# A change to a kernel

A Trainium2 kernel in Tile. Each change is traced through the code before it is run; then its result is given, and at the end why.

## The inputs

From the reference program:

~~~python
D_MODEL = 2048
BATCH = 1
SEQ = 512
DEPTH = 1
CHUNK = 64
N_META = 16
Q_BLOCK = 128
N_BRANCH = 2
BRANCH_WIDTH = D_MODEL // 2
HD_A = 128
H_A = BRANCH_WIDTH // HD_A
KV_A = H_A // 2
ROT_A = HD_A // 4
H_IDX = D_MODEL // 128
D_IDX = 64
ROT_IDX = D_IDX // 4
TOPK_MAX = 256
DK_B = 128
H_B = BRANCH_WIDTH // DK_B
DV_B = BRANCH_WIDTH // H_B
ROPE_THETA = 500000.0
EPS = 1e-6
SPLIT_SIZES = (H_A * HD_A, KV_A * HD_A, KV_A * HD_A, BRANCH_WIDTH,
               H_IDX * D_IDX, D_IDX, H_IDX,
               H_B * DK_B, H_B * DK_B, H_B * DV_B, BRANCH_WIDTH,
               N_BRANCH * D_MODEL)
N_IN = sum(SPLIT_SIZES)
kernel_name = "hybrid_dsa_hgrn2_gated_merge"
_drawn_inputs = setup_inputs
def setup_inputs(seed: int = 0) -> dict:
    key = jax.random.key(seed)
    ks = jax.random.split(key, 12)
    f32 = jnp.float32
    D = D_MODEL
    return {
        "x": jax.random.normal(ks[0], (BATCH, SEQ, D), f32),
        "meta_tokens": jax.random.normal(ks[1], (N_META, D), f32),
        "hgrn_lb_logits": 0.1 * jax.random.normal(ks[2], (DEPTH + 1, H_B * DK_B), f32),
        "norm_g": 1.0 + 0.02 * jax.random.normal(ks[3], (DEPTH, D), f32),
        "w_in": jax.random.normal(ks[4], (DEPTH, D, N_IN), f32) * D ** -0.5,
        "q_norm_g": 1.0 + 0.02 * jax.random.normal(ks[5], (DEPTH, HD_A), f32),
        "k_norm_g": 1.0 + 0.02 * jax.random.normal(ks[6], (DEPTH, HD_A), f32),
        "idx_k_norm_g": 1.0 + 0.02 * jax.random.normal(ks[7], (DEPTH, D_IDX), f32),
        "hgrn_out_norm_g": 1.0 + 0.02 * jax.random.normal(ks[8], (DEPTH, DV_B), f32),
        "w_branch": jax.random.normal(ks[9], (DEPTH, N_BRANCH, BRANCH_WIDTH, D), f32) * BRANCH_WIDTH ** -0.5,
        "w_out": jax.random.normal(ks[10], (DEPTH, D, D), f32) * D ** -0.5,
    }
def setup_inputs(seed=0):
    import zlib
    import numpy as np
    out = dict(_drawn_inputs(seed))
    spreads = {}
    factors = {'meta_tokens': 2.792,
     'hgrn_lb_logits': 8.0,
     'norm_g': 5.187,
     'q_norm_g': 8.0,
     'k_norm_g': 8.0,
     'idx_k_norm_g': 8.0,
     'hgrn_out_norm_g': 8.0}
    for name, (base, spread) in spreads.items():
        noise = np.random.default_rng([zlib.crc32(name.encode()), seed]).standard_normal(out[name].shape)
        drawn = base * np.exp(spread * noise) if base else spread * noise
        out[name] = __import__('jax').numpy.asarray(drawn.astype(out[name].dtype))
    for name, factor in factors.items():
        out[name] = (out[name] * factor).astype(out[name].dtype)
    return out
~~~

## The kernel

This version passes the check below. Parts that the changes do not touch are left out, as marked.

~~~python
from contextlib import ExitStack
import numpy as np
import concourse.bass as bass
import concourse.tile as tile
from concourse import mybir
from concourse._compat import with_exitstack
F32 = mybir.dt.float32
F32R = mybir.dt.float32r
BF16 = mybir.dt.bfloat16
U8 = mybir.dt.uint8
AF = mybir.ActivationFunctionType
OP = mybir.AluOpType
AX = mybir.AxisListType.X
D = 2048
NT = 512
NM = 16
T = NT + NM
KT = D // 128
EPS = 1e-6
TOPK = 128
NEG = -3.4e38
BIAS = -1e30
C_QA, C_KA, C_VA, C_ZA, C_QI, C_KI, C_QB, C_FB, C_IB, C_ZB, C_G = (
    0, 1024, 1536, 2048, 3072, 4096, 4176, 5200, 6224, 7248, 8272)
N_IN = 12368
LEVELS = (1, 2, 4, 8, 16, 32, 64)
KQ = (144, 272, 400, 528)
WAIT = object()
FIRST = ((0, 2), ("m", 2), (0, 1), ("m", 1), (1, 3), (0, 1), ("m", 1), (1, 1))
NEXT = {(0, 0): (1,), (0, 2): (0, "m", 1), (0, 5): (0, "m", 1), (0, 6): (2,), (0, 7): (2,), (0, 8): (3,),
        (0, 9): (2, 3), (0, 10): (2, 3), (0, 11): (3,), (0, 13): (3,), (0, 15): (2, 3), (1, 2): (2, 3),
        (1, 6): (2,)}
SPLITS = {(0, 3): 2, (0, 4): 3, (1, 9): 4, (1, 12): 5}
LAT = 180.0
ROOM = 2
SAME = {"pe": 0.0, "act": 60.0, "dve": 125.0, "pool": 60.0}
MARGIN = 300.0
NSLOT = 69
NZ = 4
class Core:
    def __init__(self, nc):
        self.nc = nc
        self.clk = {"pe": 0.0, "act": 0.0, "dve": 0.0, "pool": 0.0}
        self.wr = {}
        self.ac = {}
    def at(self, eng, cost, outs, ins):
        t = self.clk[eng]
        for a in ins:
# ... lines 49 to 66 left out
    def n(ap):
        r = 1
        for s in ap.shape[1:]:
            r *= s
        return r
    def mm(self, out, lhsT, rhs, start, stop, loose=False):
        n = self.n(rhs)
        if rhs.dtype == F32R:
            c = max(108.0, n * 0.4167 + 2.7)
        else:
            c = max(1.63 * lhsT.shape[1], n * 1.667)
        if loose:
            self.nc.tensor.matmul(out, lhsT, rhs, start=start, stop=stop, skip_group_check=True)
        else:
            self.nc.tensor.matmul(out, lhsT, rhs, start=start, stop=stop)
        return self.at("pe", c, [out], [lhsT, rhs])
    def tr(self, out, in_, ident):
        self.nc.tensor.transpose(out, in_, ident)
        return self.at("pe", 107.0, [out], [in_])
    def act(self, out, in_, f, **kw):
        self.nc.scalar.activation(out, in_, f, **kw)
        outs = [out] + ([kw["accum_out"]] if "accum_out" in kw else [])
        ins = [in_] + [v for v in kw.values() if not isinstance(v, (int, float)) and v is not kw.get("accum_out")]
        return self.at("act", 60 + 0.833 * self.n(in_), outs, ins)
    def tt(self, out, a, b, op):
        self.nc.vector.tensor_tensor(out, a, b, op=op)
        return self.at("dve", 65 + 1.042 * self.n(out), [out], [a, b])
    def ptt(self, out, a, b, op):
        self.nc.gpsimd.tensor_tensor(out, a, b, op=op)
        c = 160 * self.n(out) + 300 if op == OP.pow else 120 + 2.2 * self.n(out)
        return self.at("pool", c, [out], [a, b])
    def dma_add(self, out, a):
        self.nc.gpsimd.dma_start(out, a, accum_op=OP.add)
        return self.at("pool", 4000.0, [out], [out, a])
    def ts(self, out, a, s1, s2, op0, op1=None):
        if op1 is None:
            self.nc.vector.tensor_scalar(out, a, s1, None, op0=op0)
        else:
            self.nc.vector.tensor_scalar(out, a, s1, s2, op0=op0, op1=op1)
        ins = [a] + [s for s in (s1, s2) if s is not None and not isinstance(s, (int, float))]
        return self.at("dve", 65 + 0.53 * self.n(out), [out], ins)
    def stt(self, out, a, s, b, op0, op1):
        self.nc.vector.scalar_tensor_tensor(out, a, s, b, op0=op0, op1=op1)
        ins = [a, b] + ([] if isinstance(s, (int, float)) else [s])
        return self.at("dve", 80 + 1.042 * self.n(out), [out], ins)
    def red(self, out, a, op=OP.add):
        self.nc.vector.tensor_reduce(out, a, axis=AX, op=op)
        return self.at("dve", 65 + 1.042 * self.n(a), [out], [a])
    def dve(self, outs, ins, n, f):
        f(self.nc.vector)
        return self.at("dve", 75 + 1.042 * n, outs, ins)
    def pool(self, outs, ins, n, f):
        f(self.nc.gpsimd)
        return self.at("pool", 100 + 2 * n, outs, ins)
class Slots:
    def __init__(self, core, pool, tags, shape, space):
        self.core, self.pool, self.shape = core, pool, shape
        self.free = list(tags)
        self.last = {t: (0.0, "pe") for t in tags}
        self.tag = {}
        self.k = 0
        self.peak = 0
        self.total = len(tags)
    def get(self, name, dt=F32):
        assert self.free, "out of " + name
        t = min(self.free, key=lambda x: self.last[x][0])
        self.free.remove(t)
        self.peak = max(self.peak, self.total - len(self.free))
        self.k += 1
        a = self.pool.tile(self.shape, dt, name=f"{name}_{self.k}", tag=t)
        nm = a.tensor.name
        self.tag[nm] = t
        self.core.ac[nm] = self.last[t]
        return a
    def put(self, *aps):
        for a in aps:
            nm = a.tensor.name
            t = self.tag.pop(nm)
            self.last[t] = self.core.ac.get(nm, (0.0, "pe"))
            self.free.append(t)
    def add(self, tags):
        self.free += tags
        self.total += len(tags)
        for t in tags:
            self.last[t] = (self.core.clk["pe"], "pe")
@with_exitstack
def hybrid_kernel(ctx, tc, x, meta, vecs, w_in, rows, w_branch, w_out,
# ... lines 154 to 156 left out
    cp = ctx.enter_context(tc.tile_pool(name="consts", bufs=1))
    wp = ctx.enter_context(tc.tile_pool(name="weights", bufs=1))
    sp = ctx.enter_context(tc.tile_pool(name="slots", bufs=1))
    pp = ctx.enter_context(tc.tile_pool(name="psum", bufs=1, space=bass.MemoryType.PSUM))
    E = Core(nc)
    S = Slots(E, sp, [f"s{i}" for i in range(NSLOT)], [128, T], None)
# ... lines 163 to 166 left out
        def __init__(self, gen, prio):
            self.gen, self.prio, self.t, self.done = gen, prio, 0.0, False
        def step(self):
            try:
                r = next(self.gen)
            except StopIteration:
                self.done = True
                tasks.remove(self)
                return True
            if r is WAIT:
                return False
            self.t = r or 0.0
            return True
    def spawn(gen, prio=1):
        t = Task(gen, prio)
        i = len(tasks)
        while i and tasks[i - 1].prio > prio:
            i -= 1
        tasks.insert(i, t)
        return t
    def pump(limit=3000.0):
        moved = True
        while moved:
            moved = False
            for t in list(tasks):
                now = E.clk["pe"]
                lim = limit if t.prio < 5 else 1200.0
                if t.t + MARGIN <= now and E.clk["dve"] < now + lim and E.clk["act"] < now + limit:
                    if not t.done and t.step():
                        moved = True
                        break
    def finish(t):
        while not t.done:
            pump(1e9)
            if t.done:
                break
            nxt = [u for u in tasks if u.t > E.clk["pe"]]
            if nxt:
                E.clk["pe"] = max(E.clk["pe"], min(u.t for u in nxt))
            else:
                assert any(u.step() for u in list(tasks)), "stuck"
    need = [2]
    def bank(name):
        while len(B1.free) <= need[0]:
            yield WAIT
        return B1.get(name)
    def pair(name, keep=0):
        while len(B2.free) <= keep:
            yield WAIT
        return B2.get(name)
    def slots(name, n=1, dt=F32):
        return [S.get(name, dt) for _ in range(n)]
    def slot(name, dt=F32):
        return S.get(name, dt)
    X = {}
    blocks = [("m", NM, 0)] + [(b, 128, NM + 128 * b) for b in range(4)]
    def load_x(b, q):
        X[b] = slots("x", 4)
        for c in range(4):
            q.dma_start(X[b][c][:, :512], x[0, 128 * b:128 * b + 128, 512 * c:512 * c + 512])
    mhalf = cp.tile([128, 8], F32, name="mhalf")
    E.dve([mhalf], [], 8, lambda v: v.memset(mhalf, -0.5))
    warm = cp.tile([128, 1], F32, name="warm")
    E.act(warm, mhalf[:, 0:1], AF.Square)
    load_x(0, nc.sync)
    ident = cp.tile([128, 128], F32, name="ident")
# ... lines 233 to 237 left out
    for c in range(2):
        s = wp.tile([128, 1024], F32, name=f"xm{c}", tag=f"wh{c}")
# ... lines 240 to 244 left out
    RB = tabs[0][:, 320:512]
    tabI = tabs[1][:, 0:160].rearrange("p (b d) -> p b d", b=5)
    wi = tabs[1][:, 160:224].rearrange("p (b d) -> p b d", b=4)
    masks = cp.tile([128, 7 * 256 + 512], U8, name="masks")
    def load_consts():
        nc.sync.dma_start(RB, rows.to_broadcast([128, 192]))
        nc.sync.dma_start(tabI, tab_i)
        nc.sync.dma_start(CQ[:, :512], tab_q[:, :512])
        nc.sync.dma_start(SQ[:, :512], tab_q[:, 512:])
        nc.sync.dma_start(tabA, tab_a)
    def make_masks():
        mf = slot("mf")
        nc.sync.dma_start(mf[:, :448], masks_d)
        yield E.clk["pe"] + 3000.0
        for i in range(7):
            yield E.dve([masks], [mf], 256, lambda v: v.tensor_copy(
                masks[:, 256 * i:256 * i + 256].rearrange("p (c n) -> p c n", c=4),
                mf[:, None, 64 * i:64 * i + 64].to_broadcast([128, 4, 64])))
        yield E.dve([masks], [ident], 512, lambda v: v.tensor_copy(
            masks[:, 1792:2304].rearrange("p (c n) -> p c n", c=4), ident[:, None, :].to_broadcast([128, 4, 128])))
        S.put(mf)
    w_in2 = w_in[0]
# ... lines 267 to 269 left out
        def __init__(self, kind, c0, nc_, meta=False, mv=None, kts=KT, done=None, req=None, n=0, pre=None):
            self.kind, self.c0, self.ncols, self.meta, self.kts = kind, c0, nc_, meta, kts
            self.done, self.req, self.n, self.pre = done, req, n, pre
            self.mv = mv
            step = 8
            self.chunks = []
            for k0 in range(0, kts, step):
                ch = {"job": self, "k0": k0, "nk": step, "c0": c0, "ncols": nc_, "i": len(stream)}
                stream.append(ch)
                self.chunks.append(ch)
                ch["prep"] = len(preps_)
                preps_.append(ch)
# ... lines 282 to 297 left out
    NRAW = 6
    NWS = 3
    def load_chunk(ch):
        j, i = ch["job"], ch["i"]
        r = wp.tile([128, 1024], F32, name=f"raw{i}", tag=f"raw{i % NRAW}")
        nk, k0, c0, nc_ = ch["nk"], ch["k0"], ch["c0"], ch["ncols"]
        src = {"br": w_branch[0, j.n], "out": w_out[0]}.get(j.kind, w_in2)
        v = r[:, :nk * nc_].rearrange("p (k n) -> p k n", k=nk)
        s = src[128 * k0:128 * (k0 + nk), c0:c0 + nc_].rearrange("(k p) n -> p k n", p=128)
        nc.sync.dma_start(v, s)
        ch["raw"] = r
    def load_upto(i):
        while state["dma"] <= min(i, len(stream) - 1):
            load_chunk(stream[state["dma"]])
            state["dma"] += 1
    def split_upto(i):
        while state["split"] <= min(i, len(preps_) - 1):
            k = state["split"]
            ch = preps_[k]
            if "pair" in ch:
                prep_op(k, ch)
            else:
                split_chunk(k, ch)
            state["split"] += 1
    def hi_lo(k, src, m):
        h = wp.tile([128, 1024], F32R, name=f"wh{k}", tag=f"wh{k % NWS}")
        l = wp.tile([128, 1024], F32R, name=f"wl{k}", tag=f"wl{k % NWS}")
        E.act(h[:, :m], src, AF.Copy)
        (E.ptt if k < 6 else E.tt)(l[:, :m], src, h[:, :m].bitcast(F32), OP.subtract)
        return h, l
# ... lines 328 to 346 left out
    def sum_1(pr):
        if not hasattr(pr, "s1"):
            load_upto(pr.raw["22"]["i"])
            pr.s1 = wp.tile([128, 1024], F32, name=f"sum1_{pr.raw['11']['i']}", tag="s1")
            E.tt(pr.s1, pr.raw["21"]["raw"], pr.raw["22"]["raw"], OP.add)
    def sum_2(pr):
        if not hasattr(pr, "s2"):
            pr.s2 = wp.tile([128, 1024], F32, name=f"sum2_{pr.raw['11']['i']}", tag="s2")
            E.tt(pr.s2, pr.s1, pr.raw["11"]["raw"], OP.add)
    def sum_3(pr):
        if not hasattr(pr, "s3"):
            pr.s3 = pr.raw["21"]["raw"]
            E.dma_add(pr.s3, pr.raw["11"]["raw"])
    def sum_4(pr):
        if not hasattr(pr, "s4"):
            pr.s4 = pr.raw["12"]["raw"]
            E.dma_add(pr.s4, pr.s2)
# ... lines 364 to 381 left out
    cvec = cp.tile([128, 35], F32, name="cvec")
    MT = cp.tile([128, 256], F32, name="MT")
    lbt = cp.tile([128, 8, 4], F32, name="lbt")
    gq1 = cp.tile([128, 2], F32, name="gq1")
    tabQ = cp.tile([128, 4, 64], F32, name="tabQ")
    tabK = cp.tile([128, 5, 64], F32, name="tabK")
    def consts():
# ... lines 389 to 394 left out
        E.tt(lbt[:, :, 3], lbt[:, :, 1], lbt[:, :, 2], OP.add)
        E.dve([lbt], [lbt], 8, lambda v: v.reciprocal(lbt[:, :, 3], lbt[:, :, 3]))
        E.tt(lbt[:, :, 0], lbt[:, :, 1], lbt[:, :, 3], OP.mult)
        yield E.ts(lbt[:, :, 1], lbt[:, :, 0], -1.0, 1.0, OP.mult, OP.add)
        E.dve([gq1], [cvec], 2, lambda v: v.tensor_copy(gq1, cvec[:, 32:34]))
        E.dve([gq1], [], 2, lambda v: v.memset(gq1[0:32, :], 1.0))
        for t, o, nb in ((tabQ, 64, 4), (tabK, 128, 5)):
            E.tt(t[:, :, 0:32], tabA[:, :nb, 0:32], RB[:, None, o:o + 32].to_broadcast([128, nb, 32]), OP.mult)
# ... lines 403 to 405 left out
    st = {b: cp.tile([128, 8], F32, name=f"st{b}") for b, _, _ in blocks}
    junk = slots("junk", 2)
    def norm_x(b):
        p = NM if b == "m" else 128
        for c in range(4):
            xs, ac = X[b][c][:p, :512], st[b][:p, c:c + 1]
            if c % 2:
                E.dve([junk[c % 2], st[b]], [xs], 512, lambda v: v.scalar_tensor_tensor(
                    junk[c % 2][:p, :512], xs, 1.0, xs, op0=OP.mult, op1=OP.mult, accum_out=ac))
            else:
# ... lines 416 to 427 left out
    def halves(a):
        return a[:, :528].rearrange("p (a b) -> p a b", a=2)
    def tok(b):
        o = 128 * b + (8 if b < 2 else 16)
        return slice(o, o + 128)
# ... lines 433 to 437 left out
        pb = B1.get("px")
# ... lines 439 to 474 left out
    CQ, SQ = slot("cq"), slot("sq")
    def ki_task(kw):
        pb = yield from pair("pki")
# ... lines 478 to 514 left out
        pb = yield from pair("pki")
# ... lines 516 to 529 left out
    def idx_task(j, xq):
        a, b = slot("qpx"), slot("qxc")
        n = 512
        mask = [(i + 8 if i < 8 else (i - 8 if i < 16 else i)) for i in range(32)]
        E.dve([a], [xq], n, lambda v: v.stream_shuffle(a[:, :n], xq[:, :n], mask))
        E.tt(b[:, :n], xq[:, :n], CQ[:, :n], OP.mult)
        E.tt(a[:, :n], a[:, :n], SQ[:, :n], OP.mult)
# ... lines 537 to 550 left out
        for i in range(2):
            hd = 2 * j + i
            for qt in range(4):
                kq = KQ[qt]
                lq = st_[i][:, 128 * qt:128 * qt + 128]
                if kq > 512:
                    pb = yield from pair("psc")
                    for c in range(2):
                        E.mm(pb[:, c, :264], lq, kkH[:, 264 * c:264 * c + 264], True, False)
                        e = E.mm(pb[:, c, :264], lq, kkL[:, 264 * c:264 * c + 264], False, True)
                    v = pb[:, :, :264]
                else:
                    pb = yield from bank("psc")
                    E.mm(pb[:, :kq], lq, kkH[:, :kq], True, False)
                    e = E.mm(pb[:, :kq], lq, kkL[:, :kq], False, True)
                    v = pb[:, :kq]
                yield e
# ... lines 568 to 585 left out
    def topk_done():
        return len(topk_tasks) == 4 and all(t.done for t in topk_tasks)
    bias = [cp.tile([128, k], BF16, name=f"bias{k}") for k in KQ]
    def topk_task(qt):
# ... lines 590 to 592 left out
        sc = score[qt][:, :kq]
        E.dve([sc], [], 64, lambda v: v.memset(sc[0:64, kq - 64:kq], NEG))
        ws = slot("tk")
        w = ws[:, :kq]
        m8 = cp.tile([128, 8], F32, name=f"m8_{qt}")
        src = sc
        for r in range(TOPK // 8):
            E.dve([m8], [src], kq, lambda v: v.max(m8, src))
            e = E.dve([w], [src, m8], kq, lambda v: v.match_replace(w, m8, src, NEG))
            src = w
            yield e
# ... lines 604 to 609 left out
    KM, VX = MT[:, 0:64], MT[:, 64:128]
    vxd = tc.dram_tile([128, 64], F32, name="vxd")
    stored = set()
    def dram(name, w):
        return tc.dram_tile([128, w], F32, name=name)
# ... lines 615 to 618 left out
    def room(n, keep=4):
        while len(S.free) < n + keep:
            yield WAIT
    def keep_out(moves, tiles, e, key):
        yield e
        for dst, src in moves:
            nc.sync.dma_start(dst, src if src.dtype == F32 else src.bitcast(F32))
        S.put(*tiles)
        stored.add(key)
    def back_T(y, p, pbv):
        for b in range(4):
            e = E.tr(pbv[:, p * b:p * b + p], y[:p, 128 * b:128 * b + 128], ident[:p, :p])
        return e
    def split_T(dst, pbv, gcol, dl, c0, n):
        E.act(dst[:, c0:c0 + n], pbv, AF.Copy, scale=gq1[:, gcol:gcol + 1])
        return E.stt(dl[:, c0:c0 + n], pbv, gq1[:, gcol:gcol + 1], dst[:, c0:c0 + n].bitcast(F32),
                     OP.mult, OP.subtract)
    def ka_task(g, xk):
        yield from room(2)
        pb = yield from bank("pka")
# ... lines 639 to 646 left out
        pb = yield from bank("pka")
# ... lines 648 to 677 left out
        pb = yield from bank("pva")
# ... lines 679 to 708 left out
        e = E.tt(vS[64:80, :512], pm[:16], vS[0:16, :512].bitcast(F32), OP.subtract)
        B1.put(pm)
        yield e
    zad = [tc.dram_tile([128, 512], F32, name=f"zad{h}") for h in range(8)]
    yd = [tc.dram_tile([128, 512], F32, name=f"yd{h}") for h in range(8)]
    def spill(dst, s, e, key=None):
        yield e
        nc.sync.dma_start(dst, s[:, :512])
        S.put(s)
        if key:
            y_out.add(key)
    y_out = set()
    small = [cp.tile([128, 16], F32, name=f"small{i}") for i in range(2)]
    SC = 128.0 ** -0.5
    def q_task(h, xq):
        yield from room(2)
        pb = yield from bank("pqa")
        for b in range(4):
            e = E.tr(pb[:, 128 * b:128 * b + 128], xq[:, 128 * b:128 * b + 128], ident)
        S.put(xq)
        yield e
        y, e = yield from norm_rope(pb.rearrange("p (b d) -> p b d", b=4), 128, 4, tabQ, "qa")
        B1.put(pb)
        yield e
        yield from room(2)
        pb = yield from bank("pqa")
        e = back_T(y, 128, pb)
        yield e
        qH, qL = slot("qH", F32R), slot("qL", F32R)
        e = split_T(qH, pb, 0, qL, 0, 512)
        S.put(y)
        B1.put(pb)
        spawn(keep_out([(qd_[h][0], qH[:, :512]), (qd_[h][1], qL[:, :512])], (qH, qL), e, ("q", h)), 0)
    att = {}
    def att_task(h):
        g = h // 2
        while not vx3 or h and att.get(h - 1, 0) < 1 or not topk_done():
            yield WAIT
        yield from room(2 if g in kTH else 6, 6)
        if g not in kTH:
            for d, src, n in ((kTH, kd_[g][0], T), (kTL, kd_[g][1], T), (vH, vd_[g][0], 512), (vL, vd_[g][1], 512)):
                d[g] = slot("kv", F32R)
                nc.sync.dma_start(d[g][:, :n].bitcast(F32), src)
        qH, qL = slot("qH", F32R), slot("qL", F32R)
        for i, t in enumerate((qH, qL)):
            nc.sync.dma_start(t[:, :512].bitcast(F32), qd_[h][i])
        yield E.clk["pe"] + 7000.0
        while h and att[h - 1] < 2 or len(S.free) < 8:
            yield WAIT
        sm = small[h % 2]
        ps, pbs, vs = {}, {}, {}
        for qt in (3, 2, 1, 0):
            kq = KQ[qt]
            sl = slice(128 * qt, 128 * qt + 128)
            if kq > 512:
                pb = yield from pair("plg")
                parts = [(pb[:, c, :264], slice(264 * c, 264 * c + 264)) for c in range(2)]
                vs[qt] = pb[:, :, :264]
            else:
                if qt:
                    pb = yield from bank("plg")
                vs[qt] = pb[:, :kq] if qt else pb[:, KQ[1]:KQ[1] + kq]
                parts = [(vs[qt], slice(0, kq))]
            pbs[qt] = pb
            for o, ks in parts:
                E.mm(o, qH[:, sl], kTH[g][:, ks], True, False)
                E.mm(o, qH[:, sl], kTL[g][:, ks], False, False)
                e = E.mm(o, qL[:, sl], kTH[g][:, ks], False, True)
            if qt == 3:
                e3 = e
        S.put(qH, qL)
        att[h] = 1
        yield e3
        col = lambda qt, i: sm[:, 4 * qt + i:4 * qt + i + 1]
        for qt in (3, 2, 1, 0):
            kq = KQ[qt]
            xs = ps[qt] = slot("lg")
            f2 = (lambda a: a.rearrange("p (a b) -> p a b", a=2)) if kq > 512 else (lambda a: a)
            E.dve([xs, sm], [pbs[qt], bias[qt]], kq, lambda vv: vv.tensor_tensor_reduce(
                f2(xs[:, :kq]), vs[qt], f2(bias[qt][:, :]), SC, NEG, OP.add, OP.max, col(qt, 0)))
            if qt != 1:
                (B2 if kq > 512 else B1).put(pbs[qt])
        allc = lambda i: sm.rearrange("p (q i) -> p q i", i=4)[:, :, i]
        E.ts(allc(1), allc(0), -1.0, None, OP.mult)
        for qt in (3, 2, 1, 0):
            xs = ps[qt][:, :KQ[qt]]
            e = E.act(xs, xs, AF.Exp, bias=col(qt, 1), accum_out=col(qt, 2))
        yield e
        E.dve([sm], [sm], 4, lambda vv: vv.reciprocal(allc(3), allc(2)))
        for qt in (3, 2, 1, 0):
            xs = ps[qt][:, :KQ[qt]]
            e = E.act(xs, xs, AF.Copy, scale=col(qt, 3))
        att[h] = 2
        pv_tasks.append(spawn(pv_task(h, ps, e), 1))
    pv_tasks = []
    def pv_task(h, ps, e):
        g = h // 2
        gs = slice(128 * g, 128 * g + 128)
        for t in pv_tasks[:h]:
            while not t.done:
                yield WAIT
        yield e
        vS, pS, v3 = vx3
        po = yield from bank("pov")
        z = None
        def turn(b):
            q0 = max(b, 0)
            kp = 128 if b >= 0 else 16
            ks = slice(16 + 128 * b, 144 + 128 * b) if b >= 0 else slice(0, 16)
            pb = yield from bank("ppt")
            for qt in range(q0, 4):
                e = E.tr(pb[:kp, 128 * (qt - q0):128 * (qt - q0) + 128], ps[qt][:, ks], ident)
            if b >= 0 and b < 3:
                S.put(ps[b])
            if b == 2:
                S.put(ps[3])
            return pb, e
        pb, e = yield from turn(3)
        yield e
        for b in (3, -1, 0, 1, 2):
            n = 512 - 128 * max(b, 0)
            kp = 128 if b >= 0 else 16
            if b == 3:
                tH, tL = slot("pT"), None
                e = E.act(tH[:, :n], pb[:, :n], AF.Copy)
            elif b < 0:
                E.act(pS[0:16, :n], pb[:16, :n], AF.Copy)
                E.act(pS[64:80, :n], pb[:16, :n], AF.Copy)
                e = E.tt(pS[32:48, :n], pb[:16, :n], pS[0:16, :n].bitcast(F32), OP.subtract)
            else:
                tH, tL = slot("pTH", F32R), slot("pTL", F32R)
                E.act(tH[:, :n], pb[:, :n], AF.Copy)
                e = E.tt(tL[:, :n], pb[:, :n], tH[:, :n].bitcast(F32), OP.subtract)
            B1.put(pb)
            if b == 3:
                z = slot("za")
                nc.sync.dma_start(z[:, :512], zad[h])
            if b != 2:
                pb, e2 = yield from turn(0 if b == -1 else (-1 if b == 3 else b + 1))
            yield e
            o = po[:, 512 - n:]
            if b == 3:
                E.mm(o, v3[:, gs], tH[:, :n], True, False, loose=True)
                S.put(tH)
            elif b < 0:
                E.mm(o, vS[:96, gs], pS[:96, :n], False, False, loose=True)
            else:
                wh, wl = vH[g][:, 128 * b:128 * b + 128], vL[g][:, 128 * b:128 * b + 128]
                E.mm(o, wh, tH[:, :n], False, False, loose=True)
                E.mm(o, wh, tL[:, :n], False, False, loose=True)
                e = E.mm(o, wl, tH[:, :n], False, b == 2, loose=True)
                S.put(tH, tL)
        yield e
        e = E.tt(z[:, :512], po, z[:, :512], OP.mult)
        B1.put(po)
        if h % 2 == 1:
            S.put(kTH[g], kTL[g], vH[g], vL[g])
        if h == 7:
            S.put(*vx3)
        yield e
        yH[0, h], yL[0, h] = slot("yH", F32R), slot("yL", F32R)
        E.act(yH[0, h][:, :512], z[:, :512], AF.Copy)
        e = E.tt(yL[0, h][:, :512], z[:, :512], yH[0, h][:, :512].bitcast(F32), OP.subtract)
        S.put(z)
        yield e
    hg = {}
    on_tasks = []
    AT = []
    zd = [tc.dram_tile([128, 512], F32, name=f"zd{h}") for h in range(8)]
    VM = [cp.tile([128, 16], F32, name=f"VM{i}") for i in range(2)]
    LB = []
    def lb_task():
        LB.append((yield from pair("phl")))
        E.dve([LB[0]], [], 512, lambda v: v.memset(LB[0][:, 0], 0.0))
    def hgrn_task(h, prev):
        while prev and not prev.done:
            yield WAIT
        while not all(i in hg[h] for i in ("q", "k", "v")):
            yield WAIT
        yield hg[h]["t"]
        q, f, k, vx = (hg[h][i] for i in ("q", "f", "k", "v"))
        while not LB:
            yield WAIT
        while len(S.free) < 3:
            yield WAIT
        at = AT[0]
        mt, vt = MT, slot("vt")
        pm = LB[0][:, 1, :]
        pb = yield from bank("phv")
        E.tr(pm[:16, :128], VM[h % 2], ident)
        for c in range(4):
            e = E.tr(pb[:, 128 * c:128 * c + 128], vx[:, tok(c)], ident)
        S.put(vx)
        qa = slot("QA")
        yield max(e, E.tt(qa[:, :512], q[:, :512], f[:, 16:528], OP.mult))
        E.act(vt[:, :512], pb, AF.Copy)
        E.act(mt[:16, 0:128], pm[:16, :128], AF.Copy)
        B1.put(pb)
        pb = yield from bank("phd")
        for c in range(4):
            e = E.mm(pb[:, 128 * c:128 * c + 128], k[:, 16 + 128 * c:144 + 128 * c], q[:, 128 * c:128 * c + 128],
                     True, True)
        yield e
        E.dve([at], [pb], 512, lambda v: v.copy_predicated(at[:, :512], masks[:, 1792:2304], pb))
        B1.put(pb)
        S.put(q)
        tt_ = slot("TT")
        tcur, toff = f, 0
        nxt = 0
        for li, m in enumerate(LEVELS):
            pb = LB[0][:, 0, 256 * (li % 2):256 * (li % 2) + 256]
            qv = qa[:, :512].rearrange("p (b w m) -> p b w m", w=2, m=m)
            w = max(2 * m, 32)
            nr = w // (2 * m)
            ns = min(w, 64) if m == 64 else 32
            for c in range(4):
                for j in range(128 // w):
                    e = E.mm(pb[w * j:w * j + ns, 64 * c + w // 2 * j:64 * c + w // 2 * (j + 1)],
                             k[:, 16 + 128 * c + w * j:16 + 128 * c + w * j + ns],
                             qv[:, (128 * c + w * j) // (2 * m):(128 * c + w * j) // (2 * m) + nr, 1, :], True, True)
            yield e
            E.dve([at], [pb], 256, lambda v: v.copy_predicated(
                at[:, :512].rearrange("p (b w m) -> p b w m", w=2, m=m)[:, :, 1, :],
                masks[:, 256 * li:256 * li + 256].rearrange("p (b m) -> p b m", m=m),
                pb.rearrange("p (b m) -> p b m", m=m)))
            if m < 16:
                kv = k[:, :528]
                n = 528 // m
                roff = 16 // m
            else:
                kv = k[:, 16:528]
                n = 512 // m
                roff = 0
                if m == 16:
                    toff += 1
            tv = tcur[:, toff:toff + n].rearrange("p (b w) -> p b w", w=2)
            tr_ = tcur[:, toff + roff:toff + roff + 512 // m].rearrange("p (b w) -> p b w", w=2)
            kv = kv.rearrange("p (b w m) -> p b w m", w=2, m=m)
            E.tt(kv[:, :, 0, :], kv[:, :, 0, :], tv[:, :, 1:2].to_broadcast([128, n // 2, m]), OP.mult)
            e = E.tt(qv[:, :, 1, :], qv[:, :, 1, :], tr_[:, :, 0:1].to_broadcast([128, 256 // m, m]), OP.mult)
            e = E.tt(tt_[:, nxt:nxt + n // 2], tv[:, :, 0], tv[:, :, 1], OP.mult)
            tcur, toff = tt_, nxt
            nxt += n // 2
            if li == 0:
                S.put(f)
            yield e
        pb = yield from bank("phk")
        E.tr(pm[:16, 128:256], k[:, 0:16], ident)
        for c in range(3):
            e = E.tr(pb[:, 128 * c:128 * c + 128], k[:, 16 + 128 * c:144 + 128 * c], ident)
        S.put(k)
        yield e
        kd = slot("kd")
        E.act(mt[:16, 128:256], pm[:16, 128:256], AF.Copy)
        e = E.act(kd[:, :384], pb[:, :384], AF.Copy)
        B1.put(pb)
        yield e
        while not S.free or "z" not in hg[h]:
            yield WAIT
        z = slot("hz")
        nc.scalar.dma_start(z[:, :512], zd[h])
        pb = yield from bank("phs")
        E.mm(pb[:, 0:128], mt[:, 128:256], mt[:, 0:128], True, True)
        for c in range(3):
            e = E.mm(pb[:, 128 * c + 128:128 * c + 256], kd[:, 128 * c:128 * c + 128],
                     vt[:, 128 * c:128 * c + 128], True, True)
        S.put(kd)
        yield e
        ss = slot("S")
        E.act(ss[:, 0:128], pb[:, 0:128], AF.Copy)
        for c in range(3):
            e = E.stt(ss[:, 128 * c + 128:128 * c + 256], ss[:, 128 * c:128 * c + 128],
                      tt_[:, toff + c:toff + c + 1], pb[:, 128 * c + 128:128 * c + 256], OP.mult, OP.add)
        B1.put(pb)
        S.put(tt_)
        yield e
        po = yield from bank("pho")
        for c in range(4):
            cs = slice(128 * c, 128 * c + 128)
            E.mm(po[:, cs], at[:, cs], vt[:, cs], True, False)
            e = E.mm(po[:, cs], qa[:, cs], ss[:, cs], False, True)
        S.put(vt, qa, ss)
        yield e
        sq, on = slot("hsq"), slot("on")
        sv = sq[:, :512].rearrange("p (b d) -> p b d", b=4)
        pv = po.rearrange("p (b d) -> p b d", b=4)
        r = sq[:, 512:528]
        E.act(sv, pv, AF.Square)
        E.red(r[:, 0:4], sv)
        E.ts(r[:, 4:8], r[:, 0:4], 1.0 / 128, EPS, OP.mult, OP.add)
        e = E.ptt(r[:, 8:12], r[:, 4:8], mhalf[:, 0:4], OP.pow)
        yield e
        e = E.tt(on[:, :512].rearrange("p (b d) -> p b d", b=4), pv, r[:, 8:12, None].to_broadcast([128, 4, 128]),
                 OP.mult)
        S.put(sq)
        B1.put(po)
        if h == 7:
            S.put(at)
            B2.put(LB[0])
        yield e
        on_tasks.append(spawn(gate_task(h, on, z), 1))
    def gate_task(h, on, z):
        pb = yield from bank("pht")
        for c in range(4):
            e = E.tr(pb[:, 128 * c:128 * c + 128], on[:, 128 * c:128 * c + 128], ident)
        S.put(on)
        yield e
        e = E.stt(z[:, :512], pb, cvec[:, 34:35], z[:, :512], OP.mult, OP.mult)
        B1.put(pb)
        spawn(spill(yd[h], z, e, ('y', h)), 0)
        yield e
    def silu_mul(b, name):
        s = slot(name)
        E.act(s[:, :512], b, AF.Sigmoid)
        E.tt(s[:, :512], b, s[:, :512], OP.mult)
        B1.put(b)
        return s
    def copy_pair(b, name):
        s = slot(name)
        for i in range(2):
            E.act(s[:, 16 + 256 * i:272 + 256 * i], b[i][:, 8:264], AF.Copy)
            E.act(s[:, 8 * i:8 * i + 8], b[i][:, 0:8], AF.Copy)
        B1.put(*b)
        return s
    def d_kiwi(b):
        s = slot("kw")
        E.act(s[:80, 16:272], b[:80, 0, 8:264], AF.Copy)
        E.act(s[:80, 0:8], b[:80, 0, 0:8], AF.Copy)
        E.act(s[:80, 8:16], b[:80, 0, 264:272], AF.Copy)
        E.act(s[:80, 272:528], b[:80, 1, :256], AF.Copy)
        B2.put(b)
        spawn(ki_task(s), 0)
    def d_qi(j):
        def f(b):
            s = slot("xqi")
            E.act(s[:, :512], b, AF.Copy)
            B1.put(b)
            spawn(idx_task(j, s), 1)
        return f
    def d_za(h):
        def f(g):
            s, e = silu(g, "zs")
            spawn(spill(zad[h], s, e), 0)
        return f
    hg_tasks = []
    def meta8(t):
        return t.rearrange("p (a b) -> p a b", a=2)
    def d_ka(g):
        def f(x):
            E.act(meta8(KM[:, 16 * g:16 * g + 16]), halves(x)[:, :, 0:8], AF.Copy)
            spawn(ka_task(g, x), 1)
        return f
    def d_va(g):
        def f(x):
            E.act(meta8(VX[:, 16 * g:16 * g + 16]), halves(x)[:, :, 0:8], AF.Copy)
            spawn(va_task(g, x), 1)
        return f
    def d_qa(h):
        return lambda x: spawn(q_task(h, x), 1)
    def silu(g, name):
        s = main_slot(name)
        E.act(s[:, :512], g[:, :512], AF.Sigmoid)
        e = E.tt(s[:, :512], g[:, :512], s[:, :512], OP.mult)
        S.put(g)
        return s, e
    def d_qb(h):
        def f(g):
            hg.setdefault(h, {})["q"] = silu(g, "hq")[0]
        return f
    def d_fb(h):
        def f(g):
            s = slot("hf")
            E.act(s[:, 16:528].rearrange("p (a b) -> p a b", a=2), halves(g)[:, :, 8:264], AF.Sigmoid)
            E.act(s[:, 0:16].rearrange("p (a b) -> p a b", a=2), halves(g)[:, :, 0:8], AF.Sigmoid)
            S.put(g)
            E.ts(s[:, :528], s[:, :528], lbt[:, h, 1:2], lbt[:, h, 0:1], OP.mult, OP.add)
            k = slot("hk")
            hg[h]["t"] = E.ts(k[:, :528], s[:, :528], -1.0, 1.0, OP.mult, OP.add)
            hg[h]["f"], hg[h]["k"] = s, k
            if h == 0:
                assert len(stored) == 17
                AT.append(slot("attn"))
                spawn(lb_task(), 1)
                E.pool([MT], [], 128, lambda v: v.memset(MT, 0.0))
                E.pool([AT[0]], [], T // 2, lambda v: v.memset(AT[0], 0.0))
            hg_tasks.append(spawn(hgrn_task(h, hg_tasks[-1] if hg_tasks else None), 1))
        return f
    def d_ib(h):
        def f(g):
            E.act(VM[h % 2].rearrange("p (a b) -> p a b", a=2), halves(g)[:, :, 0:8], AF.Copy)
            hg[h]["v"] = g
        return f
    def d_zb(h):
        def f(b):
            s = silu_mul(b, "hz")
            hg.setdefault(h, {})["z"] = 1
            spawn(spill(zd[h], s, E.clk["dve"] + LAT), 0)
        return f
    def d_zp(h):
        def f(g):
            s, e = silu(g, "hz")
            hg.setdefault(h, {})["z"] = 1
            spawn(spill(zd[h], s, e), 0)
        return f
    TB = {}
# ... lines 1114 to 1141 left out
    def place_t3(k0):
        for k in range(k0, k0 + 4):
            h, l = TB[k]["t3"]
            E.act(h, TB[k]["t3f"], AF.Copy)
            E.tt(l, TB[k]["t3f"], h.bitcast(F32), OP.subtract)
            if k % 2:
                S.put(TB[k]["t3s"])
    SEVEN = (("11", "11", "x", 0), ("s2", "t2", "y", 0), ("12", "21", "x", 1), ("s3", "t3", "y", 1),
             ("s1", "t1", "z", 0), ("22", "t4", "w", 0), ("s4", "22", "z", 1))
    def main_slot(name):
        while not S.free:
            pump(1e9)
            if not S.free:
                E.clk["pe"] += 200
                assert E.clk["pe"] < 4e6, "no slot for " + name
        return slot(name)
    def run_pair(pr, nxt, late, last):
        w = pr.w
        bk, W, V = {}, slice(0, w), slice(w, 2 * w)
        for i, (wn, tn, bn, on_) in enumerate(SEVEN):
# ... lines 1162 to 1166 left out
            for k in range(8):
                th, tl = (t[:, 264 - w:264] for t in TB[k][tn])
                st_ = k == 0 and not on_
                E.mm(b, op["h"][k], th, st_, False, loose=True)
                E.mm(b, op["h"][k], tl, False, False, loose=True)
                E.mm(b, op["l"][k], th, False, k == 7, loose=True)
                pump()
            if i == 0:
# ... lines 1175 to 1229 left out
    def quarter(t, c, i, j):
        return t[0, 256 * j:256 * j + 256, c + 256 * i:c + 256 * i + 256].rearrange("(b p) n -> p b n", p=128)
    def load_xq(c):
        for i in range(2):
            for j in range(2):
                q = XQ[c, i, j] = slot("xq")
                nc.scalar.dma_start(q[:, :512].rearrange("p (b n) -> p b n", b=2), quarter(x, c, i, j))
    def store_q(c, i, j):
        q = XQ[c, i, j]
        nc.sync.dma_start(quarter(out, c, i, j), q[:, :512].rearrange("p (b n) -> p b n", b=2))
        S.put(q)
    def run_out(pr, nxt):
# ... lines 1242 to 1251 left out
        for i, (wn, tn, _, _) in enumerate(SEVEN):
# ... lines 1253 to 1257 left out
            for tb, kk in [(tb, kk) for tb in range(2) for kk in range(4)] if ends else \
# ... lines 1259 to 1261 left out
                a, z = r == kk == tb == 0, r == 1 and kk == 3
                E.mm(o, th, op["h"][kk], a, False, loose=True)
                E.mm(o, th, op["l"][kk], False, False, loose=True)
                E.mm(o, tl, op["h"][kk], False, z, loose=True)
                if ends and kk == 3:
                    hv = slice(256 * tb, 256 * tb + 256)
# ... lines 1268 to 1309 left out
    def load_gates(n, p):
        if (n, p) == (0, 7):
            g = slots("gate", 2)
        else:
            g = wp.tile([128, 1024], F32, name=f"g{n}_{p}", tag=("s2", "s1")[p % 2])
            g = [g[:, 0:512], g[:, 512:1024]]
        for i in range(2):
            nc.sync.dma_start(g[i][:, :512], gd[n][p + 8 * i])
            gate[n, p + 8 * i] = g[i]
    merged, TM = {}, {}
    yH, yL = {}, {}
    def load_y(a, b):
        yr = slots("yr", b - a)
        for h in range(a, b):
            nc.scalar.dma_start(yr[h - a][:, :512], yd[h])
        return yr
    def split_y(src, n):
        for h in range(8):
            yH[n, h], yL[n, h] = slot("yH", F32R), slot("yL", F32R)
            E.act(yH[n, h][:, :512], src[h][:, :512], AF.Copy)
            e = E.tt(yL[n, h][:, :512], src[h][:, :512], yH[n, h][:, :512].bitcast(F32), OP.subtract)
            S.put(src[h])
            yield e
# ... lines 1333 to 1377 left out
    def d_gate(n, j, c0):
        def f(g):
            E.act(g[:, c0:512], g[:, c0:512], AF.Sigmoid)
            nc.sync.dma_start(gd[n][j], g[:, :512])
            S.put(g)
        return f
    t_task = []
    def pre_t():
        t_task.extend(spawn(tops_task(i), 2) for i in range(2))
    def req_br(n, p):
        def f():
            if p == 0:
                if n:
                    load_gates(1, 0)
                else:
                    while len(pv_tasks) < 8 or not all(t.done for t in pv_tasks):
                        pump(1e9)
                        E.clk["pe"] += 200
            if p < 7:
                load_gates(n, p + 1)
            elif n == 1:
                load_gates(0, 0)
# ... lines 1400 to 1406 left out
    def two(a, b, **kw):
        jobs.append(Pair("pair", a[0], b[0], 0, 8, 8, 128, done=(a[1], b[1]), **kw))
    Q, Z, A, QA = ([(c + 128 * h, d(h)) for h in range(8)] for c, d in
                   ((C_QB, d_qb), (C_ZB, d_zp), (C_ZA, d_za), (C_QA, d_qa)))
    gates = [(n, j) for n in (1, 0) for j in range(0, 16, 2)]
    def gate_pair():
        n, j = gates.pop(0)
        c = C_G + D * n + 128 * j
        two((c, d_gate(n, j, 256)), (c + 128, d_gate(n, j + 1, 0)), f=AF.Sigmoid)
# ... lines 1416 to 1442 left out
    def mm3(o, ch, kk, kt, mh, ml, a, z):
        E.mm(o, ch["h"][kk], mh, a, False)
        E.mm(o, ch["h"][kk], ml, False, False)
        E.mm(o, ch["l"][kk], mh, False, z)
    stream[1], stream[2] = stream[2], stream[1]
    preps_[1], preps_[2] = preps_[2], preps_[1]
# ... lines 1449 to 1452 left out
    pb = B1.get("pc")
# ... lines 1454 to 1462 left out
    def step(b, n=1):
        for _ in range(n):
            next(gens[b], None)
# ... lines 1466 to 1474 left out
    def prep_next():
        p = next(preps, None)
        if p:
            prep(*p)
# ... lines 1479 to 1500 left out
    for k in E.clk:
        E.clk[k] = max(E.clk[k], E.clk["pe"]) + (2500.0 if k in ("dve", "act") else 0.0)
    npair, late = 0, []
    first_out = min(i for i, j in enumerate(jobs) if j.kind == "out")
# ... lines 1505 to 1552 left out
_INS = ["x", "meta", "vecs", "w_in", "rows", "w_branch", "w_out",
        "ident", "tab_q", "tab_a", "tab_i", "masks"]
_OUTS = [((1, 512, 2048), "float32")]
def _rope(rot):
    pos = np.arange(T, dtype=np.float32)
    inv = np.power(np.float32(500000.0), -np.arange(0, rot, 2, dtype=np.float32) / np.float32(rot)).astype(np.float32)
    ang = pos[:, None] * inv[None, :]
    return np.cos(ang).astype(np.float32), np.sin(ang).astype(np.float32)
def _tok(a):
    r = np.zeros((128, 5, a.shape[1]), np.float32)
    r[:, :4] = a[NM:].reshape(4, 128, -1).transpose(1, 0, 2)
    r[:NM, 4] = a[:NM]
    return r
def _shape_consts():
# ... lines 1567 to 1572 left out
    tab_q = np.concatenate([np.tile(c64, (2, 1))[:, NM:], np.tile(s64, (2, 1))[:, NM:]], 1)
    s = np.arange(128)[:, None]
    parts = []
    for m in LEVELS:
        i = np.arange(64)[None, :]
        p = i // m
        mk = (s >= 2 * p * m) & (s < (2 * p + 1) * m)
        parts.append(mk)
    masks = np.concatenate(parts, 1).astype(np.float32)
    return {"ident": np.eye(128, dtype=np.float32), "tab_q": np.ascontiguousarray(tab_q),
            "tab_a": tab_a, "tab_i": tab_i, "masks": masks}
def kernel(**inputs):
    import concourse.bacc as _bacc
# ... lines 1586 to 1591 left out
    data = {
        "x": c(i["x"]), "meta": c(i["meta_tokens"]), "w_in": c(i["w_in"]),
        "w_branch": c(i["w_branch"]), "w_out": c(i["w_out"]),
        "vecs": c(np.concatenate([i["norm_g"].reshape(16, 128), i["hgrn_lb_logits"].reshape(16, 128), i["q_norm_g"], i["k_norm_g"],
                                  i["hgrn_out_norm_g"]], 0)),
        "rows": c(np.concatenate([i["idx_k_norm_g"][0], qg[:32], swap(qg), kg[:32], swap(kg)])[None]),
# ... lines 1598 to 1601 left out
    for name in _INS:
        a = data[name]
        arrays[f"in_{name}_dram"] = a
        args.append(nc.dram_tensor(f"in_{name}_dram", a.shape, mybir.dt.from_np(a.dtype), kind="ExternalInput").ap())
    for k, (shape, dtype) in enumerate(_OUTS):
        dt = mybir.dt.from_np(np.dtype(dtype))
        args.append(nc.dram_tensor(f"out_{k}_dram", shape, dt, kind="ExternalOutput").ap())
# ... lines 1609 to 1613 left out
~~~

## The check

Each version is built for the chip and then run in the instruction-level simulator with its race detector on. The run must end, and the outputs must be finite and agree with the reference within bounds. A version can fail by a data race, a semaphore race, a deadlock, NaN or inf, wrong values, a read of memory that it has not written, or a refusal by the build. The simulator fills memory that was never written with NaN and refuses most reads of bytes that still belong to an earlier tile. Tile gives a tile its slot at its first write; tiles of one tag take their slots in the order in which the code first writes them, while other ready work may be reordered; a deadlock over slots is found when the kernel is built.

## Change 1, to the kernel above

~~~diff
--- before.py
+++ after.py
@@ -906,8 +906,9 @@
         B1.put(pb)
         pb = yield from bank("phd")
         for c in range(4):
-            e = E.mm(pb[:, 128 * c:128 * c + 128], k[:, 16 + 128 * c:144 + 128 * c], q[:, 128 * c:128 * c + 128],
-                     True, True)
+            for j in range(0, 128, 32):
+                o = 128 * c + j
+                e = E.mm(pb[j:j + 32, o:o + 32], k[:, 16 + o:48 + o], q[:, o:o + 32], True, True)
         yield e
         E.dve([at], [pb], 512, lambda v: v.copy_predicated(at[:, :512], masks[:, 1792:2304], pb))
         B1.put(pb)
~~~

### Trace

1. The diff has one hunk, in `hgrn_task`.
   - Before: four matmuls, one per 128-column chunk c, each with `k[:, 16 + 128*c : 144 + 128*c]` stationary (128 columns) and q's chunk moving. Each wrote `pb[:, 128*c:128*c+128]`, all 128 partitions.
   - After: sixteen matmuls with o = 128c + j for j in 0, 32, 64, 96. Each writes `pb[j:j + 32, o:o + 32]` from `k[:, 16 + o:48 + o]` and `q[:, o:o + 32]`.
   - Buffers: the PSUM tile "phd" from `B1`, and SBUF tiles k and q. No tag, pool, semaphore or slot count changes.

2. Indices.
   - First trip, c=0 j=0: o=0, k columns 16..47, q columns 0..31, out rows 0..31, columns 0..31.
   - Middle trip, c=1 j=64: o=192, k columns 208..239, q columns 192..223, out rows 64..95, columns 192..223.
   - Last trip, c=3 j=96: o=480, k columns 496..527, q columns 480..511, out rows 96..127, columns 480..511.
   - k is 528 wide (`k[:, :528]`) and q 512, so nothing leaves its tile. k and q for a given token are 16 apart, so entry (s, s) is still k·q of that token. Every diagonal entry of each 128x128 chunk is computed.

3. Is a 32-row output at partition 96 legal? The Trainium skill's TensorE page puts column tiles at output partitions 0/32/64/96, and M=32 with K=128 fits. The level loop already writes `pb[w * j:w * j + ns, ...]` with w=32, ns=32, which is this form. The output is fp32 in one bank. Closed.

4. Can `True, True` on sixteen matmuls in one bank damage a neighbour? By the skill's PSUM page, first_mm clears bits over the bank and the quadrants written, not data. Each matmul is a complete group and nothing accumulates afterwards, so earlier blocks keep their data. All sixteen use K=128, all rows of the array, so they are not different row tiles meeting in a bank. Closed.

5. What does the reader take? `E.dve([at], [pb], 512, lambda v: v.copy_predicated(at[:, :512], masks[:, 1792:2304], pb))` passes the whole tile pb: 128 partitions x 512 columns. Per partition the matmuls wrote only 32 columns in each of four chunks, 128 of 512. For partition 0 those are columns 0..31, 128..159, 256..287 and 384..415. Columns 32..127 of partition 0, among others, are written by no matmul of this tile. In all, 48 of the 64 blocks of 32x32 are unwritten.

6. Does the mask save the read? masks 1792..2303 is `ident[:, None, :]` broadcast over four chunks, so only entry (s, s) is selected, and those entries are inside the written blocks. The values stored into `at` would therefore be right. The mask decides what is stored, however; the data operand is still an access pattern over all of pb, streamed element by element. The instruction reads the unwritten bytes as an operand.

7. Does anyone else fill those bytes under this tile? pb comes from `pb = yield from bank("phd")`, which ends in `B1.get(name)`; `Slots.get` makes a new `self.pool.tile(...)` on a recycled tag. Between that get and the copy, only the sixteen matmuls touch pb. No memset or copy precedes the read. Just before it, "phv" went back with `B1.put(pb)`, and other tasks cycle these banks too, so the unwritten blocks hold either an earlier tile's data or never-written memory.

8. How do the level matmuls, which also write only blocks, avoid this? Their target is `LB[0][:, 0, ...]`, and `lb_task` runs `E.dve([LB[0]], [], 512, lambda v: v.memset(LB[0][:, 0], 0.0))` over the whole half beforehand, on that same long-lived tile. Every later predicated read there finds bytes written under its own tile. The "phd" bank has no counterpart.

9. Ordering: the DVE copy depends on all sixteen matmuls through pb, and Tile makes the semaphores from tile accesses. `B1.put(pb)` still follows the read, and `S.put(q)` follows the last use. `e` is the last matmul's estimate. No race or cycle appears. The left-out lines do not touch this pb.

10. Forecast: diagonal values, legality and ordering hold, but the first `copy_predicated` of head 0 reads three quarters of a fresh PSUM tile that this tile never wrote. It does so on every schedule. The check refuses most reads of bytes that still belong to an earlier tile, and that comes before any output is compared. The remaining doubt is whether masked-off elements count as read; the full operand pattern says they do.

Verdict before the run: it reads memory that it has not written, or goes out of bounds (chance of passing: 8 in 100).

### Result

The version read memory that it had not written, or went out of bounds.

~~~text
RuntimeError: Attempt to read data for psum tensor phd_192_6545 (id: 212) accessed memory that's potentially conflicting with
  - pqa_181_6055 (line 136, id: 200)
  - py_186_6261 (line 136, id: 205)
~~~

## Trying a fix

Step 5 found it: `phd_192_6545` (id 212) is read over all 512 columns, but 48 of its 64 blocks are unwritten and still belong to `pqa_181_6055` (id 200) and `py_186_6261` (id 205). The copy must take only the written blocks.

~~~diff
--- before.py
+++ after.py
@@ -911,5 +911,8 @@
                 e = E.mm(pb[j:j + 32, o:o + 32], k[:, 16 + o:48 + o], q[:, o:o + 32], True, True)
         yield e
-        E.dve([at], [pb], 512, lambda v: v.copy_predicated(at[:, :512], masks[:, 1792:2304], pb))
+        for j in range(0, 128, 32):
+            dg = lambda a: a.rearrange("p (c n) -> p c n", c=4)[:, :, j:j + 32]
+            E.dve([at], [pb], 128, lambda v: v.copy_predicated(
+                dg(at[j:j + 32, :512]), dg(masks[j:j + 32, 1792:2304]), dg(pb[j:j + 32, :])))
         B1.put(pb)
         S.put(q)
~~~

Each of four copies reads 32 partitions by four runs of 32 columns, exactly the blocks that the sixteen matmuls wrote, and together they cover every selected diagonal entry. The level loop already uses three-dimensional predicated copies. New risks are predicated copies starting at partitions 32, 64 and 96, and a changed clock estimate, 833 against 608, that could alter task order and slot use. Both look small. Chance of passing: 88 in 100.

The patched version passed the check.

The run confirms that the sixteen matmuls can stay once the copies read only their blocks; the patched version was not run on a chip. The patch cures the read and adds no wait beyond those of the data, at the price of four DVE instructions for one. "The copy must take only the written blocks" is too strong: filling the whole of `pb` before the matmuls would also cover the old read.

## Why change 1 failed

The rule comes from the stated check, by which the simulator refuses most reads of bytes that still belong to an earlier tile, and from the result: a predicate does not narrow the data operand of this copy. Before the change, the four matmuls wrote all 128 partitions of all four chunks, so the full read was covered.

On a chip, likely only the checker objects: PSUM there returns old data, and the identity mask drops it, since every selected entry was freshly computed (not run).

The trace in hindsight. Steps 5 and 7 decided it, and they hold, as do the index trips of step 2. The result settles step 10's doubt, whether masked-off elements count as read: they do. For the bytes that the message reports, it also settles step 7's alternative between an earlier tile's data and never-written memory: it names earlier tiles. That the failure came at head 0 is not shown by the message. Step 9's word on left-out lines carried no weight. The ordering and legality closures of steps 3, 4 and 9 fit the patched version, which keeps the same sixteen matmuls and passed.

To carry over. When a change shrinks what is written into a tile, check that every later read's full operand pattern shrinks with it, or that something else writes the rest first; a predicate mask on the copy does not excuse unwritten bytes in the data operand here.
